# A change to a kernel

A Trainium2 kernel in raw Bass. Each change is traced through the code before it is run; then its result is given, and at the end why.

## The inputs

From the reference program:

~~~python
D_MODEL = 1024
BATCH = 1
SEQ = 1024
DEPTH = 1
GRID_W = 64
CTX_LEN = 256
N_MOD = 6
EPS = 1e-6
RW_HEAD_DIM = 64
RW_HEADS = (D_MODEL // 2) // RW_HEAD_DIM
RW_WIDTH = RW_HEADS * RW_HEAD_DIM
RW_DECAY_LORA = 64
RW_AAA_LORA = 64
RW_GATE_LORA = 128
RW_GN_EPS = 1e-5 * RW_HEAD_DIM
CONV_K = 3
HG_KEY_DIM = 64
HG_VAL_DIM = 64
HG_HEADS = (D_MODEL // 2) // HG_VAL_DIM
HG_KWIDTH = HG_HEADS * HG_KEY_DIM
HG_VWIDTH = HG_HEADS * HG_VAL_DIM
HG_CHUNK = 32
D_MIX = RW_WIDTH + HG_VWIDTH
IN_SPLITS = (RW_WIDTH, RW_WIDTH, RW_WIDTH, 2 * RW_DECAY_LORA, 2 * RW_AAA_LORA, RW_GATE_LORA,
             HG_KWIDTH, HG_KWIDTH, HG_KWIDTH, HG_VWIDTH, HG_VWIDTH)
P_IN = sum(IN_SPLITS)
N_EXPERTS = 64
N_GROUPS = 8
TOPK_GROUPS = 4
TOP_K = 8
D_EXPERT = D_MODEL // 4
D_SHARED = D_MODEL // 4
ROUTE_SCALE = 2.5
MOE_BLOCK = 256
CONV_WIDTH = 4
MIX_WIDTH = 2 * D_MODEL
ATT_HEAD_DIM = 64
ATT_WIDTH = MIX_WIDTH // 4
ATT_HEADS = ATT_WIDTH // ATT_HEAD_DIM
Q_BLOCK = 128
SSD_HEAD_DIM = 64
def setup_inputs(seed=0):
    out = dict(first_inputs(seed))
    for name, value in second_inputs(seed + 1).items():
        if name != "x":
            out[name + "_2"] = value
    return out
def setup_inputs(seed=0):
    import zlib
    import numpy as np
    out = dict(_drawn_inputs(seed))
    spreads = {}
    factors = {'rw_lnx_g': 2.978,
     'rw_lnx_b': 5.606,
     'hg_norm_g': 2.914,
     'q_norm_g_2': 8.0,
     'k_norm_g_2': 8.0,
     'ssd_conv_b_2': 3.518,
     'lru_b_a_2': 63.082,
     'lru_b_x_2': 29.348}
    for name, (base, spread) in spreads.items():
        noise = np.random.default_rng([zlib.crc32(name.encode()), seed]).standard_normal(out[name].shape)
        drawn = base * np.exp(spread * noise) if base else spread * noise
        out[name] = jnp.asarray(drawn.astype(out[name].dtype))
    for name, factor in factors.items():
        out[name] = (out[name] * factor).astype(out[name].dtype)
    return out
~~~

## The kernel

This version passes the check below. Parts that the changes do not touch are left out, as marked.

~~~python
from contextlib import ExitStack
import concourse.bass as bass
from concourse import mybir
import numpy as np
F32 = mybir.dt.float32
F32R = mybir.dt.float32r
BF16 = mybir.dt.bfloat16
I32 = mybir.dt.int32
U32 = mybir.dt.uint32
ALU = mybir.AluOpType
ACT = mybir.ActivationFunctionType
AX = mybir.AxisListType
P = 128
BANK = 512
D = 1024
KD = D // P
SEQ = 1024
CTX = 256
TOK = CTX + SEQ
GRID_W = 64
GRID_H = SEQ // GRID_W
HEAD = 64
HEADS = 8
WID = HEADS * HEAD
QT = WID // P
# ... lines 26 to 29 left out
HG_CHUNK = 32
HG_CHUNKS = TOK // HG_CHUNK
TILES = TOK // P
# ... lines 33 to 40 left out
N_EXPERTS = 64
# ... lines 42 to 46 left out
SSD_HEADS = 16
# ... lines 48 to 50 left out
SSD_CONV = SSD_WIDTH + 2 * SSD_GROUPS * SSD_STATE
SSD_CHUNKS = SEQ // P
CONV_WIDTH = 4
# ... lines 54 to 61 left out
def chunks(n, size=BANK):
# ... lines 63 to 73 left out
class Stage:
    def __init__(self, nc, name):
        self.nc, self.name, self.ctx, self.sems = nc, name, ExitStack(), []
    def __enter__(self):
        self.ctx.__enter__()
        self.ctx.enter_context(self.nc.allow_non_contiguous_dma(reason="columns of small parameters"))
# ... lines 80 to 82 left out
    def sb(self, name, shape, dt=F32):
        return self.ctx.enter_context(self.nc.sbuf_tensor(f"{self.name}_{name}", shape, dt))
    def psum(self, name, shape):
        return self.ctx.enter_context(self.nc.psum_tensor(f"{self.name}_{name}", shape, F32))
    def sem(self, name):
        self.sems.append(self.ctx.enter_context(self.nc.semaphore(f"{self.name}_{name}")))
        return self.sems[-1]
# ... lines 90 to 93 left out
        for sem in self.sems:
            self.nc.gpsimd.sem_clear(sem)
        self.nc.all_engine_barrier()
def column(ap, n=P):
    return ap.rearrange("(k p) -> p k", p=n)
def constant_tiles(nc, ctx):
    def sb(name, shape):
        return ctx.enter_context(nc.sbuf_tensor(name, shape, F32))
    return {
        "ident": sb("ident", [P, P]),
# ... lines 104 to 111 left out
    def keep(ap, pattern, base, mult, op=ALU.is_ge):
# ... lines 113 to 128 left out
    for half in range(2):
# ... lines 130 to 139 left out
        for half in range(2):
# ... lines 141 to 154 left out
def modulation(nc, consts, c, c_ctx, w_mod, b_mod, mods):
    GROUPS, APART, RING = 4, 32, 8
    PARTS = N_MOD * D // (GROUPS * BANK)
# ... lines 158 to 161 left out
        bias, res = st.sb("bias", [P, PARTS, BANK]), st.sb("res", [P, PARTS, BANK])
        ps = st.psum("ps", [P, 2, GROUPS, BANK])
# ... lines 164 to 214 left out
def project_first(nc, consts, x, cx, mods, norm_g, w, par, rw, hg):
# ... lines 216 to 220 left out
    PER = len(kinds)
# ... lines 222 to 230 left out
    RC, HC = HALF // RW_CHUNK, HALF // HG_CHUNK
# ... lines 232 to 234 left out
    with Stage(nc, "front") as st:
# ... lines 236 to 243 left out
        cols, taps = st.sb("cols", [P, QT, 8]), st.sb("taps", [P, QT, 3, 9])
        lb = st.sb("lb", [P, QT, 4, 2])
        reset = st.sb("reset", [P, 2, HALF])
        tot, htot = st.sb("tot", [P, 2, RC]), st.sb("htot", [P, 2, HC])
        ms = st.sb("ms", [P, 2, 4])
        ps = st.psum("ps", [P, 2, 2, BANK])
        aux = st.psum("aux", [P, 2, 2, BANK])
        rows_loaded, eps_made, once, lb_diff, lb_sig = (st.sem(n) for n in ("rows_loaded", "eps_made", "once", "lb_diff", "lb_sig"))
        x_ready = [st.sem(f"x_ready{u}") for u in range(2)]
        rooted, scaled, y_made, turned, high_made, low_made = (
            st.sem(n) for n in ("rooted", "scaled", "y_made", "turned", "high_made", "low_made"))
        w_ready = [st.sem(f"w_ready{u}") for u in range(2)]
        w_rounded, w_split, mm_done, evicted = (st.sem(n) for n in ("w_rounded", "w_split", "mm_done", "evicted"))
# ... lines 257 to 273 left out
        ONCE = 7 + 12 + 3 + 4
# ... lines 275 to 345 left out
            def params(j):
                if j == 1:
                    for u, name in ((W0, "w0"), (A0, "a0")):
                        for d in range(2):
                            sp.dma_start(cols[:, :, u + d], column(par[name][d])).then_inc(once, 16)
                    for u, name in ((KKC, "k_k"), (KA, "k_a"), (RK, "r_k")):
                        sp.dma_start(cols[:, :, u], column(par[name])).then_inc(once, 16)
                elif j == 2:
                    for u, name in enumerate(("w2", "a2", "g2")):
                        sp.dma_start(w2[:, u, :], par[name]).then_inc(once, 16)
                    for layer in range(2):
                        for d in range(2):
                            sp.dma_start(lb[:, :, layer, d], column(par["lb"][d, layer])).then_inc(once, 16)
                elif j >= 3:
                    for i in range(QT):
                        sp.dma_start(taps[:, i, j - 3, :], par["conv"][:, (j - 3) * WID + i * P:(j - 3) * WID + (i + 1) * P].rearrange("t p -> p t"))\
                            .then_inc(once, 16)
# ... lines 363 to 553 left out
            def factors(n, d):
                act.wait_ge(logs[d], n + 1)
                inc, exc, neg = (("cm0", "ex0", "ng0"), ("sw1", "ex1", "ng1"))[d]
                nc.scalar.activation(tot[:, d, :], by(b(("cm0", "cm1")[d]), RW_CHUNK)[:, :, RW_CHUNK - 1], ACT.Exp, scale=-C)
                nc.scalar.activation(b(neg), b(inc), ACT.Exp, scale=C)
                nc.scalar.activation(b(exc), b(exc), ACT.Exp, scale=-C)
                act.drain()
                nc.scalar.activation(b(inc), b(inc), ACT.Exp, scale=-C).then_inc(exps[d], 1)
# ... lines 562 to 660 left out
        def _(dve):
# ... lines 662 to 712 left out
            def factors(n, d):
                inc, exc, neg, sa, kd = (("cm0", "ex0", "ng0", "sa0", "kd0"), ("sw1", "ex1", "ng1", "sa1", "kd1"))[d]
                dve.wait_ge(exps[d], n + 1)
                nc.vector.scalar_tensor_tensor(b(exc), b("kk"), -1.0, b(exc), ALU.mult, ALU.mult)
                nc.vector.tensor_tensor(b(inc), b("rc"), b(inc), ALU.mult)
                nc.vector.tensor_tensor(b(sa), b(sa), b(neg), ALU.mult)
                dve.drain()
                nc.vector.tensor_tensor(b(neg), b(kd), b(neg), ALU.mult).then_inc(fac_made[d], 1)
# ... lines 721 to 833 left out
def last_of(ap, n):
    return ap.rearrange("p (h o) -> p h o", o=1).broadcast_to([ap.shape[0], ap.shape[1], n])
class Counts:
    def __init__(self, units, steps_of):
        self.at = {}
        for n in range(units):
            for name in steps_of(n):
                self.at[n, name] = len(self.at) + 1
# ... lines 842 to 848 stand in the diff
    LEVELS = 5
    OFFSET = 6
    A, R, B, K, V = 0, 1, 2, 0, 1
    with Stage(nc, "rwmix") as st:
        def each(name, shape):
            return [st.sb(f"{name}{u}", shape) for u in range(GROUPS)]
        src, kv = each("src", [P, 2, 3, 2, P]), each("kv", [P, 2, 2, 2, P])
# ... lines 856 to 867 left out
        tot = st.sb("tot", [P, GROUPS, 2, 2 * TILES])
        lnx, eps = st.sb("lnx", [P, 2, QT]), st.sb("eps", [P, 1])
        ps = [st.psum(f"ps{u}", [P, 2, BANK]) for u in range(GROUPS)]
        once, totals = st.sem("once"), st.sem("totals")
        loaded = [[st.sem(f"loaded{u}{z}") for z in range(2)] for u in range(GROUPS)]
# ... lines 873 to 943 left out
        def half(c):
            return slice(c * HEAD, (c + 1) * HEAD)
# ... lines 946 to 962 left out
        def _(sp):
            def load(n, u):
                z, rows = n % 2, slice(u * P, (u + 1) * P)
                PE.wait(sp, products[u], n - 2, "st1")
                for d in range(2):
                    a = tile_of(n, d)
                    tk = slice(a * P, (a + 1) * P)
                    sp.dma_start(src[u][:, z, :, d, :], rw["abrk"][d, 0:3, rows, tk].rearrange("j p t -> p j t"))\
                        .then_inc(loaded[u][z], 16)
                    for c in range(2):
                        tk = slice(a * P + c * HEAD, a * P + (c + 1) * HEAD)
                        sp.dma_start(kv[u][:, z, K, d, half(1 - c)], rw["k"][d, rows, tk]).then_inc(loaded[u][z], 16)
                        sp.dma_start(kv[u][:, z, V, d, half(1 - c)], rw["v"][rows, tk]).then_inc(loaded[u][z], 16)
# ... lines 976 to 981 left out
            def store(n, u):
                PO.wait(sp, by_pool[u], n + 1, "gate")
                for d in range(2):
                    sp.dma_start(mix[u * P:(u + 1) * P, latent_columns(n, d)], res[u][:, d * P:(d + 1) * P]).then_inc(stored[u], 16)
            load(0, 0)
            for d in range(2):
                sp.dma_start(tot[:, :, d, :], rw["tot"][d].rearrange("(u p) c -> p u c", p=P)).then_inc(totals, 16)
            for u in range(1, GROUPS):
                load(0, u)
            sp.dma_start(lnx[:, 0, :], column(par["lnx_g"])).then_inc(once, 16)
            sp.dma_start(lnx[:, 1, :], column(par["lnx_b"])).then_inc(once, 16)
            for n in range(1, TILES + 3):
                for u in range(GROUPS):
                    if second(n - 3):
                        store(n - 3, u)
                    if n < TILES:
# ... lines 998 to 1003 stand in the diff
        def _(pe):
            def body(n, p, u, b):
                z = n % 2
                x = src[u][:, z]
                def turned_inverse():
                    for e in range(2):
                        op = nc.tensor.transpose(b[:, 0, span(TT_AT + e * P, P)], T[u][:, 2 * e:2 * e + 2, :], consts["ident"][:, :])
                    return op
                if p == "turn":
                    pe.wait_ge(loaded[u][z], (n // 2 + 1) * (16 * LOADS))
# ... lines 1014 to 1016 left out
                            op = nc.tensor.transpose(b[:, bank, span(first + d * P, P)], rows[:, d], consts["ident"][:, :])
# ... lines 1018 to 1034 left out
                        op = nc.tensor.transpose(b[:, 0, span(TT_AT + e * P, P)], TT[u][:, e], consts["ident"][:, :])
# ... lines 1036 to 1108 left out
                        op = nc.tensor.transpose(b[:, 0, span(TT_AT + e * P, P)], yn[u][:, e, :], consts["ident"][:, :])
# ... lines 1110 to 1239 left out
        def _(pool):
            def body(n, p, u, b):
# ... lines 1242 to 1263 left out
                elif p[:2] == "as":
# ... lines 1265 to 1269 left out
                    if s == 0 or n < LAST:
                        pool.wait_ge(totals, 32)
                        for d in range(2):
                            a = 2 * tile_of(n, d) + chunk_of(s, d)
                            op = nc.gpsimd.tensor_tensor(faded[u][:, s, d, :], S[u][:, z, s, d, :],
                                                         tot[:, u, d, a:a + 1].broadcast_to([P, HEAD]), ALU.mult)
                        op.then_inc(by_pool[u], 1)
                elif p == "gate":
# ... lines 1278 to 1280 left out
                    nc.gpsimd.tensor_tensor(res[u][:, :], res[u][:, :], bg[u][:, y % 2, 0], ALU.add)
# ... lines 1282 to 1288 stand in the diff
    SECOND = FIRST + LAT_TILES
    def tile_of(n):
# ... lines 1291 to 1293 left out
        return CTX_TILES - 1 - r if r < CTX_TILES else TILES + CTX_TILES - 1 - r
    def quarter(d, c):
        return c if d == 0 else NC - 1 - c
    def turned_at(n):
        out = [("kh", n + 1)] if n + 1 < UNITS else []
        return out + ([("i", tile_of(n + 2))] if FIRST <= n + 2 < SECOND else [])
    events = [("i", 0), ("kh", 0), ("i", 1)]
    for n in range(UNITS):
        events += turned_at(n) + ([("sum", n - 1)] if n > SECOND else [])
    events.append(("sum", UNITS - 1))
# ... lines 1304 to 1311 stand in the diff
        scm = st.sb("scm", [P, 2, 2, QT, P])
# ... lines 1313 to 1326 stand in the diff
        block = st.block()
        def half(h):
            return slice(h * HEAD, (h + 1) * HEAD)
# ... lines 1330 to 1335 stand in the diff
            return slice(a, a + P)
# ... lines 1337 to 1339 left out
        def _(sp):
            def factors(r2, d):
# ... lines 1342 to 1359 stand in the diff
            for r2 in range(2, TILES // 2):
                for d in range(2):
                    if r2 == 2:
                        sp.wait_ge(kv_ready, 2 + d + 1)
                    else:
                        sp.wait_ge(o_ready, 4 * (r2 - 2) + 2 + d - FIRST + 1)
                    factors(r2, d)
            for n in range(SECOND, UNITS):
                sp.wait_ge(made, n - SECOND + 1)
                sp.dma_start(mix[WID:2 * WID, latent(n)].rearrange("(j p) t -> p j t", p=P), yacc[:, :, latent(n)]).then_inc(stored, 16)
            sp.wait_ge(stored, 16 * (UNITS - SECOND))
        @block.tensor
        def _(pe):
            def turn(e):
                kind, n = e
                if kind == "i":
                    pe.wait_ge(i_loaded[0 if n < CTX_TILES else 1], 16)
                    cols = ii[:, :, n * P:(n + 1) * P]
                else:
                    r2, d = n // 4, n % 2
                    pe.wait_ge(loaded[d][r2 % 2], 16 if r2 == 0 else 64 * ((r2 + 1) // 2) + (16 if r2 % 2 == 0 else 0))
                    cols = part(n, "kh")
# ... lines 1382 to 1384 left out
                    op = nc.tensor.transpose(turns[:, j * P:(j + 1) * P], cols[:, j, :], consts["ident"][:, :])
# ... lines 1386 to 1395 left out
            def contributions(n):
# ... lines 1397 to 1400 left out
                for j in range(QT):
                    for w in range(NC):
                        tk = slice(w * HG_CHUNK, (w + 1) * HG_CHUNK)
# ... lines 1404 to 1541 left out
        ps = st.psum("ps", [P, 2, 2, BANK])
# ... lines 1543 to 1644 left out
        rw = st.sb("rw", [P, KD, N_EXPERTS])
# ... lines 1646 to 1650 left out
        top, tot = st.sb("top", [P, 8]), st.sb("tot", [P, 2])
        before, base = st.sb("before", [P, P]), st.sb("base", [P, N_EXPERTS])
# ... lines 1653 to 1657 left out
        ps, pt = tb["ps"], st.psum("pt", [P, 2, BANK])
# ... lines 1659 to 1951 left out
SPOTS = 4
# ... lines 1953 to 1958 left out
IN_FLIGHT = 8
EXPERTS_AHEAD = 4
# ... lines 1961 to 1985 left out
        row = st.sb("row", [P, SPOTS], U32)
# ... lines 1987 to 1990 left out
        loaded, gu_ready, sg_ready, hid_ready, y_ready, y_used = (
            st.sem(n) for n in ("loaded", "gu_ready", "sg_ready", "hid_ready", "y_ready", "y_used"))
# ... lines 1993 to 2006 left out
                    sp.sem_inc(tb["loaded"][e], 16)
# ... lines 2008 to 2051 left out
                op = nc.tensor.transpose(own_row[:, j * P:(j + 1) * P], own[:, 0, j:j + 1], consts["ident"][:, :])
# ... lines 2053 to 2063 left out
                    nc.tensor.transpose(place_rows, places[:, :], consts["ident"][:, :]).then_inc(places_turned, 1)
# ... lines 2065 to 2132 left out
def routed_experts(nc, consts, yn, tb, routed, gain, total):
# ... lines 2134 to 2139 left out
    KC = KD // CH
# ... lines 2141 to 2143 left out
    with Stage(nc, "routed") as st:
# ... lines 2145 to 2160 left out
        loaded = tb["loaded"]
# ... lines 2162 to 2249 left out
        def _(pe):
# ... lines 2251 to 2261 left out
            def up(j, b):
# ... lines 2263 to 2266 left out
                for c in range(CH):
                    copies(up_step(j, c))
                    for k in range(c * KC, (c + 1) * KC):
                        cols = slice((k - c * KC) * BANK, (k - c * KC + 1) * BANK)
# ... lines 2271 to 2274 left out
            def down(j, b):
# ... lines 2276 to 2279 left out
                for m in range(MT):
                    copies(down_step(j, m))
                    at = place_of(0, m) if ends(j) else place_of(b + 1, CH + m)
                    for h in range(2):
                        cols = slice(h * BANK, (h + 1) * BANK)
# ... lines 2285 to 2299 left out
                    op = nc.tensor.transpose(p_h[:, k * P:(k + 1) * P], hid[:, k * P:(k + 1) * P], consts["ident"][:, :])
# ... lines 2301 to 2426 left out
def first_block(nc, consts, i, s):
    mods, mix = s["mods"], s["mix"]
    rw, hg = s["rw"], s["hg"]
    modulation(nc, consts, i["c"], i["c_ctx"], i["w_mod"], i["b_mod"], mods)
    project_first(nc, consts, i["x"][0], i["ctx"][0], mods, i["norm1_g"][0], i["w_in"][0], {
        "conv": i["rw_conv"][0].rearrange("y x c -> (y x) c"), "w0": i["rw_w0"][0], "a0": i["rw_a0"][0],
# ... lines 2433 to 2440 stand in the diff
    gain = mods[0:1, 5 * D:6 * D]
    with ExitStack() as ctx:
        def sb(name, shape, dt=F32):
            return ctx.enter_context(nc.sbuf_tensor("moe_" + name, shape, dt))
        tb = {"slots": sb("slots", [P, QUADS + 4, 2]), "owner": sb("owner", [1, SPOTS * OWNERS], I32),
              "done": sb("done", [1, N_EXPERTS], I32), "counts": sb("counts", [P, N_EXPERTS]), "tok": sb("tok", [P, LAT_TILES]),
              "to": sb("to", [P, LAT_TILES * TOP_K], U32),
              "sent": [ctx.enter_context(nc.semaphore(f"rows_sent{u}")) for u in range(IN_FLIGHT)],
              "placed": ctx.enter_context(nc.semaphore("rows_placed")), "xg": sb("xg", [P, 2, D + N_EXPERTS]),
              "idx": [sb(f"idx{b}", [P, 1], U32) for b in range(4)], "idx_made": ctx.enter_context(nc.semaphore("idx_made")),
              "scattered": [ctx.enter_context(nc.semaphore(f"scattered{u}")) for u in range(2)],
              "gathered": [ctx.enter_context(nc.semaphore(f"gathered{u}")) for u in range(2)]}
# ... lines 2453 to 2459 left out
        tb["sh_loaded"] = ctx.enter_context(nc.semaphore("sh_loaded"))
        tb["loaded"] = [ctx.enter_context(nc.semaphore(f"exp_loaded{w}")) for w in range(EXPERTS_AHEAD)]
        with nc.psum_tensor("moe_ps", [P, 2, 2, BANK], F32) as ps:
# ... lines 2463 to 2487 left out
def attention(nc, consts, proj, at, mix, next_loads):
    KC = HEAD + 4
# ... lines 2490 to 2508 left out
        after = st.sb("after", [P, P])
# ... lines 2510 to 2569 left out
                    op = nc.tensor.transpose(large[:, i % 2, t * P:(t + 1) * P], vf[i][:, t * P:(t + 1) * P], consts["ident"][:, :])
# ... lines 2571 to 2639 left out
            nc.vector.tensor_copy(ident_b[:, :], consts["ident"][:, :])
# ... lines 2641 to 2677 left out
    def __init__(self, nc, ctx):
        def sb(name, shape):
            return ctx.enter_context(nc.sbuf_tensor("ssd_" + name, shape, F32))
        XT = SSD_WIDTH // P
        self.row, self.bc = sb("row0", [P, SSD_HEADS, 2 * P]), sb("bc0", [P, 2, SSD_GROUPS, 2 * P])
        self.xf, self.zf = sb("xf0", [P, XT, 2 * P]), sb("zf0", [P, XT, 2 * P])
        self.da = sb("da", [SSD_HEADS, 2, SEQ])
        self.dskip, self.ng = sb("dskip", [P, XT]), sb("ng", [P, XT])
        self.rows_loaded, self.x_loaded, self.z_loaded, self.da_loaded, self.small = (
            ctx.enter_context(nc.semaphore("ssd_" + n)) for n in ("rows_loaded0", "x_loaded0", "z_loaded0", "da_loaded", "small"))
        self.sems = [self.rows_loaded, self.x_loaded, self.z_loaded, self.da_loaded, self.small]
    def load(self, sp, proj, par, sd):
        sp.dma_start(self.da[:, 0, :], sd["dt"]).then_inc(self.da_loaded, 16)
        sp.dma_start(self.da[:, 1, :], sd["acs"]).then_inc(self.da_loaded, 16)
        ssd_load_x(sp, self.xf, sd, 0).then_inc(self.x_loaded, 16)
        for j in range(2):
            ssd_load_bc(sp, self.bc, sd, 0, j).then_inc(self.rows_loaded, 16)
        ssd_load_row(sp, self.row, sd, 0).then_inc(self.rows_loaded, 16)
        for h in range(2):
            sp.dma_start(self.dskip[h * HEAD:(h + 1) * HEAD, :], par["d"].rearrange("(o j h) -> o j h", o=1, h=2)[:, :, h]
                         .broadcast_to([HEAD, SSD_WIDTH // P])).then_inc(self.small, 16)
        sp.dma_start(self.ng[:, :], column(par["norm_g"])).then_inc(self.small, 16)
        ssd_load_z(sp, self.zf, proj, 0).then_inc(self.z_loaded, 16)
# ... lines 2701 to 2714 left out
        xf, zf, bc, row = ([t, st.sb(n, t.shape)] for n, t in (("xf1", first.xf), ("zf1", first.zf), ("bc1", first.bc), ("row1", first.row)))
        da, dskip, ng = first.da, first.dskip, first.ng
# ... lines 2717 to 2726 left out
        eps = st.sb("eps", [P, 1])
        px, py, pst = (st.psum(n, [P, 2, BANK]) for n in ("px", "py", "pst"))
# ... lines 2729 to 2903 left out
                op = nc.vector.tensor_scalar(skip[:, j, :], consts["ident"][:, :], dskip[:, j:j + 1], None, ALU.mult)
# ... lines 2905 to 2960 left out
def project_second(nc, consts, total, last_g, h, norm_g, w, par, proj, at, sd, mix):
# ... lines 2962 to 2964 left out
    XB = SSD_CONV // P
# ... lines 2966 to 2973 left out
    DT0 = 32
    FT = DT0 + SSD_HEADS
    parts = chunks(SEQ)
    with Stage(nc, "pre") as st:
# ... lines 2978 to 2988 left out
        gi, th, inv, root, decay, hl = buf
# ... lines 2990 to 3006 stand in the diff
        x_squared, xg_made, squared, mean, rooted, inverted, h_made, y_made, turned, high_made, low_made = (
# ... lines 3008 to 3010 left out
        w_split, mm_done, evicted = st.sem("w_split"), st.sem("mm_done"), st.sem("evicted")
# ... lines 3012 to 3018 left out
# ... lines 3019 to 3025 stand in the diff
                return order[s - lag][1]
            return None
        def qk_at_step(s, lag):
            for j, kind in enumerate(("q", "k")):
# ... lines 3030 to 3035 left out
        def _(sp):
            def weights(s):
                kind, i, row = order[s]
# ... lines 3039 to 3041 left out
                if kind == "small":
                    sp.wait_ge(zeroed, 1)
# ... lines 3044 to 3046 left out
                else:
                    sp.dma_start(wt[:, u], w[:, row:row + P].rearrange("(k p) m -> p k m", p=P)).then_inc(w_ready[u], 16)
            def stores(s):
# ... lines 3050 to 3056 left out
                if s - 3 in plain:
                    c = plain.index(s - 3)
                    row = order[s - 3][2]
                    sp.wait_ge(evicted, s - 2)
                    sp.dma_start(proj[row:row + P, :], xv[:, c % 2, :]).then_inc(plain_sent[c % 2], 16)
# ... lines 3062 to 3076 left out
                if i is not None:
                    sp.wait_ge(l_made, i + 1)
                    sp.dma_start(mix[WID + SSD_WIDTH + i * P:WID + SSD_WIDTH + (i + 1) * P, :], hl[:, :]).then_inc(l_sent, 16)
# ... lines 3080 to 3107 stand in the diff
                    .then_inc(rows_loaded[j], 16)
            sums_of(1)
            for t in range(LAT_TILES + 1):
# ... lines 3111 to 3123 stand in the diff
                stores(s)
# ... lines 3125 to 3127 left out
            for u in range(2):
                sp.wait_ge(plain_sent[u], 16 * (len(plain) // 2))
                sp.wait_ge(xbc_sent[u], 16 * (XB // 2))
# ... lines 3131 to 3138 stand in the diff
                nc.gpsimd.tensor_tensor(parts_t[t % 2][2], parts_t[t % 2][2], parts_t[t % 2][3], ALU.add).then_inc(paired, 1)
# ... lines 3140 to 3150 left out
        def _(pe):
# ... lines 3152 to 3158 left out
            def sums_of(t):
                pe.wait_ge(parts_ready[t % 2], 16 * SPOTS * (t // 2 + 1))
                for a in range(2):
                    if t >= 1:
                        pe.wait_ge(xg_made, 2 * t - 1 + a)
                    for j in range(SPOTS - 1):
                        if j == 2:
                            pe.wait_ge(paired, t + 1)
                        op = nc.tensor.matmul(ps[:, a, BANK:2 * BANK], consts["ident"][:, :], parts_t[t % 2][j][:, a * BANK:(a + 1) * BANK],
# ... lines 3168 to 3170 left out
            sums_of(1)
# ... lines 3172 to 3177 stand in the diff
                    product(t - 6, *parts[0])
# ... lines 3179 to 3181 left out
                for k in range(KD):
                    op = nc.tensor.transpose(aux[:, t % 2, k * P:(k + 1) * P], yb[:, t % 2, k * P:(k + 1) * P], consts["ident"][:, :])
# ... lines 3184 to 3186 left out
            for s in range(N):
                pe.wait_ge(w_split, s + 1)
                if s >= 2:
                    pe.wait_ge(evicted, s - 1)
# ... lines 3191 to 3201 left out
                i = at_step(s, "xl", 1)
# ... lines 3203 to 3208 stand in the diff
                    for j in range(2):
                        for a, n in parts:
                            op = nc.tensor.matmul(aux[:, j, a:a + n], lw[:, i, j, :], xc[:, a:a + n], start=True, stop=True)
                    op.then_inc(gates_ready, 1)
# ... lines 3213 to 3218 stand in the diff
                        act.wait_ge(summed, 2 * t + a + 1)
                        act.drain()
                        nc.scalar.activation(xl[:, a * BANK:(a + 1) * BANK], ps[:, a, BANK:2 * BANK], ACT.Square, scale=D ** -0.5,
# ... lines 3222 to 3227 left out
                if t >= 2:
                    act.wait_ge(turned, t - 1)
                    nc.scalar.copy(a_high[:, :, (t - 2) * P:(t - 1) * P], aux[:, t % 2, :].rearrange("p (k t) -> p k t", k=KD))\
                        .then_inc(high_made, 1)
                if t < LAT_TILES:
                    act.wait_ge(inverted, t + 1)
# ... lines 3234 to 3245 stand in the diff
                m = qk_at_step(s, 2)
# ... lines 3247 to 3250 left out
                if m is not None:
# ... lines 3252 to 3254 left out
                    nc.scalar.copy(qk_high[m % 2], xq[m % 4][:, :]).then_inc(qk_rounded, 1)
                i = at_step(s, "xl", 2)
                if i is not None:
# ... lines 3258 to 3264 left out
                    nc.scalar.activation(th[:, :], aux[:, 0, :], ACT.Sigmoid, bias=lcols[:, 1, i:i + 1]).then_inc(gates_read, 1)
# ... lines 3266 to 3275 left out
                kind, i, _ = order[s]
# ... lines 3277 to 3284 stand in the diff
                    m = 2 * i + (kind == "k")
# ... lines 3286 to 3291 left out
                    nc.scalar.copy(xq[b][:, :], src).then_inc(evicted, 1)
                elif kind == "xl":
                    if i >= 1:
                        act.wait_ge(l_conv, i)
                    nc.scalar.copy(xl[:, :], src).then_inc(evicted, 1)
                elif kind == "zl":
                    if i >= 1:
                        act.wait_ge(l_made, i)
                    nc.scalar.activation(z[:, :], src, ACT.Silu).then_inc(evicted, 1)
                elif kind == "xbc":
# ... lines 3302 to 3305 left out
                    nc.scalar.copy(xb[:, i % 2, :], src).then_inc(evicted, 1)
# ... lines 3307 to 3312 left out
        def _(dve):
# ... lines 3314 to 3318 left out
            for t in range(LAT_TILES):
# ... lines 3320 to 3322 left out
                for a in range(2):
                    cols = slice(a * BANK, (a + 1) * BANK)
                    dve.wait_ge(x_squared, 2 * t + a + 1)
                    nc.vector.tensor_tensor(xv[:, u, cols], ps[:, a, BANK:2 * BANK], last_row[:, cols], ALU.mult).then_inc(xg_made, 1)
# ... lines 3327 to 3340 left out
            for t in range(LAT_TILES - 3, LAT_TILES):
# ... lines 3342 to 3354 stand in the diff
                log1p(nc, dve, ft[:, 3, :], ft[:, 1, :], ft[:, 4, :], ft[:, 5, :])
# ... lines 3356 to 3358 left out
# ... lines 3359 to 3365 stand in the diff
                nc.vector.tensor_copy(high, f[:, 3, :])
# ... lines 3367 to 3372 left out
            def queries_keys(m):
# ... lines 3374 to 3380 left out
                dve.wait_ge(evicted, step[("q", "k")[j], i] + 1)
# ... lines 3382 to 3433 left out
def second_block(nc, consts, i, s, out):
    h, proj, mix = s["h"], s["proj2"], s["mix2"]
# ... lines 3436 to 3448 left out
def two_blocks(nc, i, out):
    def dram(name, shape):
        return nc.dram_tensor(name, shape, F32, kind="Internal").ap()
    rw = {"abrk": dram("rw_abrk", (2, 4, WID, TOK)), "bg": dram("rw_bg", (2, WID, SEQ))}
    for j, n in enumerate(("a", "r", "b", "k")):
        rw[n] = rw["abrk"][:, j]
# ... lines 3455 to 3457 left out
    hg = {n: dram("hg_" + n, (2, WID, TOK)) for n in ("qs", "ks", "qc", "kh")}
# ... lines 3459 to 3471 left out
        consts = constant_tiles(nc, ctx)
# ... lines 3473 to 3480 left out
_OUTS = [((1, SEQ, D), "float32")]
def kernel(**inputs):
# ... lines 3483 to 3492 left out
    shape, dtype = _OUTS[0]
# ... lines 3494 to 3497 left out
~~~

## The check

Each version is built for the chip and then run in the instruction-level simulator with its race detector on. The run must end, and the outputs must be finite and agree with the reference within bounds. A version can fail by a data race, a semaphore race, a deadlock, NaN or inf, wrong values, a read of memory that it has not written, or a refusal by the build. The simulator fills memory that was never written with NaN and refuses most reads of bytes that still belong to an earlier tile. The race detector takes semaphore waits and drains, with what follows from them, as order. Queue order serves between TensorE's matmuls and transposes, except in the row-tile case below; on another engine it does not order a compute instruction's write after an earlier compute instruction's read, whatever the distance. It also counts as data races, when nothing orders them, two engines on one PSUM bank and 32-partition quadrant, reads included; two matmuls from different row tiles of one tiling mode into one bank and quadrant; and two Pool instructions in which different Q7 cores both read or both write the same 16 partitions, the cores being counted from each operand's start partition. A wait on an engine's compute instruction covers its earlier compute instructions. Most reads of SBUF or PSUM bytes last written under another tensor's name are refused, padding included.

## Change 1, to the kernel above

~~~diff
--- before.py
+++ after.py
@@ -842,7 +842,7 @@
     def wait(self, eng, sem, n, name):
         if n >= 0:
             eng.wait_ge(sem, self.at[n, name])
-def rwkv_mix(nc, consts, rw, par, mix):
+def rwkv_mix(nc, consts, rw, par, mix, next_loads):
     GROUPS = QT
     LAST = TILES - 1
     MASK_AFTER, MASK_FROM, MASK_LEVEL = 0, 1, 2
@@ -998,6 +998,8 @@
                         load(n, u)
                     if second(n - 1) and n - 1 < TILES:
                         load_gates(n - 1, u)
+                if n == TILES:
+                    next_loads(sp)
             for u in range(GROUPS):
                 sp.wait_ge(stored[u], 32 * (LAT_TILES // 2))
         @block.tensor
@@ -1282,7 +1284,27 @@
                     pool.drain()
                     nc.gpsimd.tensor_tensor(res[u][:, :], res[u][:, :], bg[u][:, y % 2, 1], ALU.mult).then_inc(by_pool[u], 1)
             interleaved(body)
-def hgrn_mix(nc, consts, hg, par, mix):
+class HgFirst:
+    def __init__(self, nc, ctx):
+        def sb(name, shape):
+            return ctx.enter_context(nc.sbuf_tensor("hgfirst_" + name, shape, F32))
+        def sem(name):
+            return ctx.enter_context(nc.semaphore("hgfirst_" + name))
+        self.kh, self.ii = sb("kh", [P, 2, QT, 2 * P]), sb("ii", [P, QT, TOK])
+        self.tot, self.ng = sb("tot", [P, 2, QT, HG_CHUNKS]), sb("ng", [P, 1])
+        self.once = sem("once")
+        self.i_loaded = [sem(f"i_loaded{u}") for u in range(2)]
+        self.loaded = [[sem(f"loaded{d}{u}") for u in range(2)] for d in range(2)]
+    def load(self, sp, hg, norm_g):
+        for d in range(2):
+            sp.dma_start(self.kh[:, d], hg["kh"][d, :, 0:CTX].rearrange("(j p) t -> p j t", p=P)).then_inc(self.loaded[d][0], 16)
+        sp.dma_start(self.ii[:, :, 0:CTX], hg["i"][:, 0:CTX].rearrange("(j p) t -> p j t", p=P)).then_inc(self.i_loaded[0], 16)
+        for d in range(2):
+            sp.dma_start(self.tot[:, d], hg["tot"][d].rearrange("(j p) c -> p j c", p=P)).then_inc(self.once, 16)
+        for h in range(2):
+            sp.dma_start(self.ng[h * HEAD:(h + 1) * HEAD, :], norm_g.rearrange("(p o) -> p o", o=1)).then_inc(self.once, 16)
+        sp.dma_start(self.ii[:, :, CTX:TOK], hg["i"][:, CTX:TOK].rearrange("(j p) t -> p j t", p=P)).then_inc(self.i_loaded[1], 16)
+def hgrn_mix(nc, consts, begun, hg, mix):
     NC = P // HG_CHUNK
     UNITS = 2 * TILES
     FIRST = 2 * CTX_TILES
@@ -1304,8 +1326,7 @@
     event = {e: k for k, e in enumerate(events)}
     with Stage(nc, "hgmix") as st:
         src = [st.sb(f"src{d}", [P, 2, 4, QT, 2 * P]) for d in range(2)]
-        tot = st.sb("tot", [P, 2, QT, HG_CHUNKS])
-        ii = st.sb("ii", [P, QT, TOK])
+        tot, ii, ng = begun.tot, begun.ii, begun.ng
         g = st.sb("g", [P, QT, SEQ])
         rows = st.sb("rows", [P, TILES, WID])
         kht = st.sb("kht", [P, 2, WID])
@@ -1313,14 +1334,14 @@
         s = [st.sb(f"s{d}", [P, 2 * NC, QT, HEAD]) for d in range(2)]
         yacc = st.sb("yacc", [P, QT, SEQ])
         sq = st.sb("sq", [P, 2, QT, P])
-        ng, eps = st.sb("ng", [P, 1]), st.sb("eps", [P, 1])
+        eps = st.sb("eps", [P, 1])
         kv = st.psum("kv", [P, NC, BANK])
         turns = st.psum("turns", [P, BANK])
         sc = st.psum("sc", [P, 2, BANK])
         po = st.psum("po", [P, BANK])
-        once, g_loaded, eps_made = st.sem("once"), st.sem("g_loaded"), st.sem("eps_made")
-        i_loaded = [st.sem(f"i_loaded{u}") for u in range(2)]
-        loaded = [[st.sem(f"loaded{d}{u}") for u in range(2)] for d in range(2)]
+        g_loaded, eps_made = st.sem("g_loaded"), st.sem("eps_made")
+        once, i_loaded, loaded = begun.once, begun.i_loaded, begun.loaded
+        st.sems.extend([once] + i_loaded + loaded[0] + loaded[1])
         turned, turns_read, scored, masked, kv_ready, states, o_ready, o_copied, o_added, squared, rooted, made, stored = (
             st.sem(n) for n in ("turned", "turns_read", "scored", "masked", "kv_ready", "states", "o_ready", "o_copied", "o_added",
                                 "squared", "rooted", "made", "stored"))
@@ -1330,6 +1351,8 @@
         def part(n, name):
             r, d = n // 2, n % 2
             inner = r % 2 if d == 0 else 1 - r % 2
+            if r < 2:
+                return begun.kh[:, d, :, inner * P:(inner + 1) * P]
             return src[d][:, r // 2 % 2, ("kh", "qs", "ks", "qc").index(name), :, inner * P:(inner + 1) * P]
         def latent(n):
             a = tile_of(n) * P - CTX
@@ -1342,18 +1365,8 @@
                 first = min(tile_of(4 * r2 + d), tile_of(4 * r2 + 2 + d)) * P
                 tk = slice(first, first + 2 * P)
                 for k, name in enumerate(("kh", "qs", "ks", "qc")):
-                    if r2 or k == 0:
-                        sp.dma_start(src[d][:, r2 % 2, k], hg[name][d, :, tk].rearrange("(j p) t -> p j t", p=P))\
-                            .then_inc(loaded[d][r2 % 2], 16)
-            for d in range(2):
-                factors(0, d)
-                if d == 0:
-                    sp.dma_start(ii[:, :, 0:CTX], hg["i"][:, 0:CTX].rearrange("(j p) t -> p j t", p=P)).then_inc(i_loaded[0], 16)
-            for d in range(2):
-                sp.dma_start(tot[:, d], hg["tot"][d].rearrange("(j p) c -> p j c", p=P)).then_inc(once, 16)
-            for h in range(2):
-                sp.dma_start(ng[half(h), :], par["norm_g"].rearrange("(p o) -> p o", o=1)).then_inc(once, 16)
-            sp.dma_start(ii[:, :, CTX:TOK], hg["i"][:, CTX:TOK].rearrange("(j p) t -> p j t", p=P)).then_inc(i_loaded[1], 16)
+                    sp.dma_start(src[d][:, r2 % 2, k], hg[name][d, :, tk].rearrange("(j p) t -> p j t", p=P))\
+                        .then_inc(loaded[d][r2 % 2], 16)
             for d in range(2):
                 factors(1, d)
             sp.dma_start(g[:], hg["g"].rearrange("(j p) t -> p j t", p=P)).then_inc(g_loaded, 16)
@@ -2433,8 +2446,12 @@
         "k_k": i["rw_k_k"][0], "k_a": i["rw_k_a"][0], "r_k": i["rw_r_k"][0].rearrange("h d -> (h d)"),
         "w2": i["rw_w2"][0].rearrange("d r c -> (d r) c"), "a2": i["rw_a2"][0].rearrange("d r c -> (d r) c"),
         "g2": i["rw_g2"][0], "lb": i["hg_lb_logits"]}, rw, hg)
-    rwkv_mix(nc, consts, rw, {"lnx_g": i["rw_lnx_g"][0], "lnx_b": i["rw_lnx_b"][0]}, mix)
-    hgrn_mix(nc, consts, hg, {"norm_g": i["hg_norm_g"][0]}, mix)
+    with ExitStack() as ctx:
+        begun = HgFirst(nc, ctx)
+        def next_loads(sp):
+            begun.load(sp, hg, i["hg_norm_g"][0])
+        rwkv_mix(nc, consts, rw, {"lnx_g": i["rw_lnx_g"][0], "lnx_b": i["rw_lnx_b"][0]}, mix, next_loads)
+        hgrn_mix(nc, consts, begun, hg, mix)
     moe_block(nc, consts, i, s)
 def moe_block(nc, consts, i, s):
     mods = s["mods"]
@@ -2990,17 +3007,26 @@
         wide = st.sb("wide", [P, 6, SEQ])
         ft = wide[0:FT]
         parts_t = [[buf[j][:, :] for j in range(4)], [wide[:, j, :] for j in range(4)]]
-        fcol = st.sb("fcol", [FT, 4])
+        rate = st.sb("rate", [FT, 1])
         g_all = st.sb("g_all", [P, D])
         ms = st.sb("ms", [P, 2, 8])
         gcol = st.sb("gcol", [P, 2])
-        xtaps, xbias = st.sb("xtaps", [P, XB, CONV_WIDTH]), st.sb("xbias", [P, XB])
-        ltaps, lcols = st.sb("ltaps", [P, QT, CONV_WIDTH]), st.sb("lcols", [P, 3, QT])
+        ROWS = CONV_WIDTH * (XB + QT) + XB + 4 * QT + 4
+        prow, cols = st.sb("prow", [ROWS, P]), st.sb("cols", [P, ROWS])
+        at_l, at_b = CONV_WIDTH * XB, CONV_WIDTH * (XB + QT)
+        xtaps = cols[:, 0:at_l].rearrange("p (t n) -> p n t", t=CONV_WIDTH)
+        ltaps = cols[:, at_l:at_b].rearrange("p (t n) -> p n t", t=CONV_WIDTH)
+        xbias = cols[:, at_b:at_b + XB]
+        lcols = cols[:, at_b + XB:at_b + XB + 3 * QT].rearrange("p (j n) -> p j n", j=3)
+        lam_row = cols[:, ROWS - 4 - QT:ROWS - 4]
+        q_col, k_col = cols[:, ROWS - 4:ROWS - 3], cols[:, ROWS - 3:ROWS - 2]
+        f_col, a_col = cols[0:FT, ROWS - 2:ROWS - 1], cols[0:FT, ROWS - 1:ROWS]
         lw = st.sb("lw", [P, QT, 2, P])
         lam = st.sb("lam", [P, 6, QT])
         ps = st.psum("ps", [P, 2, 2 * BANK])
         aux = st.psum("aux", [P, 2, 2 * BANK])
-        once, lam_loaded, zeroed = st.sem("once"), st.sem("lam_loaded"), st.sem("zeroed")
+        rows_zeroed, params_loaded, cols_turned, cols_made = (st.sem(n) for n in ("rows_zeroed", "params_loaded", "cols_turned", "cols_made"))
+        lw_loaded, zeroed, scaled = st.sem("lw_loaded"), st.sem("zeroed"), st.sem("scaled")
         rows_loaded, paired = [st.sem(f"rows_loaded{j}") for j in range(2)], st.sem("paired")
         parts_ready, summed = [st.sem(f"parts_ready{u}") for u in range(2)], st.sem("summed")
         h_sent = [st.sem(f"h_sent{u}") for u in range(4)]
@@ -3019,7 +3045,7 @@
         lam_abs, lam_made, l_conv, gates_ready, gates_read, gates_made, l_made, l_sent = (
             st.sem(n) for n in ("lam_abs", "lam_made", "l_conv", "gates_ready", "gates_read", "gates_made", "l_made", "l_sent"))
         block = st.block()
-        ONCE = 4 + 2 + 1 + XB + 1 + QT + 3 + 4 * QT
+        PARAMS = 2 + 1 + 4 + 4 + 3
         M = 2 * QT
         def at_step(s, kind, lag=0):
             if 0 <= s - lag < N and order[s - lag][0] == kind:
@@ -3080,28 +3106,32 @@
             def sums_of(t):
                 for j in range(SPOTS):
                     sp.dma_start(parts_t[t % 2][j], total[j * PART + t * P:j * PART + (t + 1) * P, :]).then_inc(parts_ready[t % 2], 16)
+            def param(row, n, value, a=0):
+                size = value.shape[-1]
+                sp.dma_start(prow[row:row + n, a:a + size], value).then_inc(params_loaded, 16)
             def params(t):
                 if t == 0:
-                    sp.dma_start(lam[:, 0, :], column(par["lam"])).then_inc(lam_loaded, 16)
+                    sp.wait_ge(rows_zeroed, 1)
+                    param(0, at_l, par["conv_w"].rearrange("t (n p) -> (t n) p", p=P))
+                    param(at_l, CONV_WIDTH * QT, par["l_conv_w"].rearrange("t (n p) -> (t n) p", p=P))
+                    param(at_b, XB, par["conv_b"].rearrange("(n p) -> n p", p=P))
+                    for j, name in enumerate(("l_conv_b", "b_a")):
+                        param(at_b + XB + j * QT, QT, par[name].rearrange("(n p) -> n p", p=P))
+                elif t == 1:
+                    for j, name in enumerate(("b_x", "lam")):
+                        param(at_b + XB + (j + 2) * QT, QT, par[name].rearrange("(n p) -> n p", p=P))
                     for j, name in enumerate(("q_g", "k_g")):
                         for hh in range(2):
-                            sp.dma_start(gcol[hh * HEAD:(hh + 1) * HEAD, j:j + 1], par[name].rearrange("(p o) -> p o", o=1))\
-                                .then_inc(once, 16)
-                    sp.dma_start(fcol[0:HEADS, 0:1], par["f_b"].rearrange("(p o) -> p o", o=1)).then_inc(once, 16)
-                    for j, name in enumerate(("dt_bias", "a_log")):
-                        sp.dma_start(fcol[DT0:FT, j:j + 1], par[name].rearrange("(p o) -> p o", o=1)).then_inc(once, 16)
-                    sp.dma_start(xbias[:, :], column(par["conv_b"])).then_inc(once, 16)
-                    for j, name in enumerate(("l_conv_b", "b_a", "b_x")):
-                        sp.dma_start(lcols[:, j, :], column(par[name])).then_inc(once, 16)
-                elif t <= QT:
-                    i = t - 1
-                    for n in range(XB // QT * i, XB // QT * (i + 1)):
-                        sp.dma_start(xtaps[:, n, :], par["conv_w"][:, n * P:(n + 1) * P].rearrange("t p -> p t")).then_inc(once, 16)
-                    sp.dma_start(ltaps[:, i, :], par["l_conv_w"][:, i * P:(i + 1) * P].rearrange("t p -> p t")).then_inc(once, 16)
+                            param(ROWS - 4 + j, 1, par[name].rearrange("(o p) -> o p", o=1), hh * HEAD)
+                elif t == 2:
+                    for row, name, a in ((ROWS - 2, "f_b", 0), (ROWS - 2, "dt_bias", DT0), (ROWS - 1, "a_log", DT0)):
+                        param(row, 1, par[name].rearrange("(o p) -> o p", o=1), a)
+                else:
+                    sp.wait_ge(zeroed, 1)
                     for j, name in enumerate(("w_a", "w_x")):
                         for b in range(2):
-                            sp.dma_start(lw[b * HEAD:(b + 1) * HEAD, i, j, b * HEAD:(b + 1) * HEAD], par[name][2 * i + b])\
-                                .then_inc(once, 16)
+                            sp.dma_start(lw[b * HEAD:(b + 1) * HEAD, :, j, b * HEAD:(b + 1) * HEAD],
+                                         par[name].rearrange("(i b) r c -> b r i c", b=2)[b]).then_inc(lw_loaded, 16)
             sums_of(0)
             for j, row in enumerate((last_g, norm_g)):
                 sp.dma_start((last_row, g_all)[j][:, :], row.rearrange("(o e) -> o e", o=1).broadcast_to([P, D]))\
@@ -3111,13 +3141,13 @@
                 if t + 2 < LAT_TILES:
                     sp.wait_ge(summed, 2 * t + 2)
                     sums_of(t + 2)
+                if t < 4:
+                    params(t)
                 if t in (3, 4):
                     weights(t - 3)
                 if t >= 1:
                     sp.wait_ge(h_made, t)
                     sp.dma_start(h[(t - 1) * P:t * P, :], h_t[(t - 1) % 4]).then_inc(h_sent[(t - 1) % 4], 16)
-                if t >= 4:
-                    params(t - 4)
             for s in range(N + 8):
                 if 2 <= s < N:
                     weights(s)
@@ -3131,8 +3161,8 @@
             sp.wait_ge(l_sent, 16 * QT)
         @block.gpsimd
         def _(pool):
+            nc.gpsimd.memset(prow[:, :], 0.0).then_inc(rows_zeroed, 1)
             nc.gpsimd.memset(wt[:, 0], 0.0)
-            nc.gpsimd.memset(fcol[:, :], 0.0)
             nc.gpsimd.memset(lw[:], 0.0).then_inc(zeroed, 1)
             def pair(t):
                 pool.wait_ge(parts_ready[t % 2], 16 * SPOTS * (t // 2 + 1))
@@ -3172,6 +3202,11 @@
             for t in range(LAT_TILES):
                 if t + 2 < LAT_TILES:
                     sums_of(t + 2)
+                if t == 4:
+                    pe.wait_ge(params_loaded, 16 * PARAMS)
+                    nc.tensor.transpose(ps[:, 1, 0:ROWS], prow[:, :], consts["ident"][0:ROWS, 0:ROWS]).then_inc(cols_turned, 1)
+                if t == 7:
+                    pe.wait_ge(cols_made, 1)
                 if t in (6, 7):
                     pe.wait_ge(w_split, t - 5)
                     pe.wait_ge(low_made, LAT_TILES // 2)
@@ -3203,6 +3238,7 @@
                 if i is not None:
                     pe.wait_ge(l_conv, i + 1)
                     if i == 0:
+                        pe.wait_ge(lw_loaded, 64)
                         pe.wait_ge(guarded, M)
                     else:
                         pe.wait_ge(gates_read, i)
@@ -3213,6 +3249,9 @@
         @block.scalar
         def _(act):
             for t in range(LAT_TILES + 2):
+                if t == 6:
+                    act.wait_ge(cols_turned, 1)
+                    nc.scalar.copy(cols[:, :], ps[:, 1, 0:ROWS]).then_inc(cols_made, 1)
                 if t < LAT_TILES:
                     u = t % 2
                     for a in range(2):
@@ -3234,12 +3273,11 @@
                     if t >= 4:
                         act.wait_ge(h_sent[t % 4], 16)
                     nc.scalar.activation(h_t[t % 4], xv[:, u, :], ACT.Copy, scale=ms[:, u, 4:5]).then_inc(h_made, 1)
-            act.wait_ge(lam_loaded, 16)
-            nc.scalar.activation(lam[:, 1, :], lam[:, 0, :], ACT.Abs)
+            act.wait_ge(cols_made, 1)
+            nc.scalar.activation(lam[:, 1, :], lam_row, ACT.Abs)
             act.drain()
             nc.scalar.activation(lam[:, 1, :], lam[:, 1, :], ACT.Exp, scale=-1.0).then_inc(lam_abs, 1)
-            act.wait_ge(once, 16 * ONCE)
-            nc.scalar.activation(fcol[DT0:FT, 2:3], fcol[DT0:FT, 1:2], ACT.Exp)
+            nc.scalar.activation(rate[DT0:FT, 0:1], a_col[DT0:FT], ACT.Exp)
             for u in range(4):
                 act.wait_ge(h_sent[u], 16 * (LAT_TILES // 4))
             for s in range(N + 2):
@@ -3277,8 +3315,8 @@
                 src = ps[:, s % 2, :]
                 act.wait_ge(mm_done, s + 1)
                 if kind == "small":
-                    nc.scalar.activation(ft[:, 1, :], src[0:FT], ACT.Abs, bias=fcol[:, 0:1])
-                    nc.scalar.activation(ft[:, 2, :], src[0:FT], ACT.Identity, bias=fcol[:, 0:1]).then_inc(evicted, 1)
+                    nc.scalar.activation(ft[:, 1, :], src[0:FT], ACT.Abs, bias=f_col)
+                    nc.scalar.activation(ft[:, 2, :], src[0:FT], ACT.Identity, bias=f_col).then_inc(evicted, 1)
                     act.drain()
                     nc.scalar.activation(ft[:, 1, :], ft[:, 1, :], ACT.Exp, scale=-1.0).then_inc(f_abs, 1)
                 elif kind in ("q", "k"):
@@ -3342,13 +3380,15 @@
                 low(t)
             dve.wait_ge(lam_abs, 1)
             log1p(nc, dve, lam[:, 2, :], lam[:, 1, :], lam[:, 3, :], lam[:, 4, :])
-            nc.vector.tensor_scalar(lam[:, 3, :], lam[:, 0, :], -1.0, 0.0, ALU.mult, ALU.max)
+            nc.vector.tensor_scalar(lam[:, 3, :], lam_row, -1.0, 0.0, ALU.mult, ALU.max)
             dve.drain()
             nc.vector.tensor_tensor(lam[:, 4, :], lam[:, 3, :], lam[:, 2, :], ALU.add)
             dve.drain()
             nc.vector.tensor_scalar(lam[:, 5, :], lam[:, 4, :], 4.0, None, ALU.mult).then_inc(lam_made, 1)
-            dve.wait_ge(once, 16 * ONCE)
-            nc.vector.tensor_scalar(gcol[:, 0:1], gcol[:, 0:1], HEAD ** -0.5, None, ALU.mult)
+            dve.wait_ge(cols_made, 1)
+            nc.vector.tensor_scalar(gcol[:, 0:1], q_col, HEAD ** -0.5, None, ALU.mult)
+            nc.vector.tensor_copy(gcol[:, 1:2], k_col).then_inc(scaled, 1)
+            dve.wait_ge(scaled, 1)
             def gates_and_steps():
                 f, t = ft[0:HEADS], ft[DT0:FT]
                 dve.wait_ge(f_abs, 1)
@@ -3359,7 +3399,7 @@
                 nc.vector.memset(t[:, 5, :], 1.0)
                 dve.drain()
                 nc.vector.memset(t[:, 5, :].rearrange("p (c t) -> p c t", t=P)[:, :, 0:1], 0.0)
-                nc.vector.tensor_scalar(t[:, 4, :], t[:, 3, :], fcol[DT0:FT, 2:3], -1.0, ALU.mult, ALU.mult)
+                nc.vector.tensor_scalar(t[:, 4, :], t[:, 3, :], rate[DT0:FT, 0:1], -1.0, ALU.mult, ALU.mult)
                 nc.vector.tensor_tensor_scan(f[:, 3, :], f[:, 4, :], f[:, 5, :], 0.0, ALU.mult, ALU.add)
                 dve.drain()
                 high, low = f[:, 0, :].bitcast(F32R), f[:, 1, :].bitcast(F32R)
~~~

### Trace

1. Hunks in the diff's order.
   - `rwkv_mix` takes `next_loads` and calls it on SP at `n == TILES`.
   - `HgFirst` holds `kh`, `ii`, `tot`, `ng` and 7 semaphores, filled by `load`.
   - `hgrn_mix` borrows these, extends `st.sems`, and `part` returns `begun.kh` for `r < 2`. `factors` always moves four names, and the first loads are removed.
   - `first_block` opens an ExitStack around both stages.
   - `project_second`: `fcol`, the old taps and `once` give way to `prow`, `cols`, `rate` and new semaphores. Parameters come as rows, are transposed into `ps[:, 1, 0:ROWS]` and copied to `cols`. `lw` has its own semaphore, and readers change to `lam_row`, `q_col`, `k_col`, `f_col`, `a_col`.

2. Is `next_loads` reached? The loop is `range(1, TILES + 3)`, n = 1..12, and TILES = 10, so it is called once, at n = 10. It issues kh for d = 0,1 (16 on each `loaded[d][0]`), ii's first part (16 on `i_loaded[0]`), two tot and two ng (64 on `once`), and ii's rest (16 on `i_loaded[1]`). The removed code gave the same amounts. The sources in `hg` come from the front stage, not from rwmix.

3. Can the transfers in flight across rwmix's end meet a clear? That exit clears `self.sems` of rwmix only; the begun semaphores join the list in hgmix. Their storage comes from the outer ExitStack, so rwmix's tensors cannot overlap it, and hgmix's cannot either. They are cleared at hgmix's end. PE waits on `i_loaded` and `loaded` are printed; the wait on `once` is in left-out lines, with unchanged count. The `ng` column is issued inside a Stage, which has entered `allow_non_contiguous_dma`.

4. Does `begun.kh` hold what units 0..3 read? For r2 = 0 the old `first` was min of two context tiles, 0, so `tk` was 0:256, the same as `0:CTX`. `inner` is r % 2 for d = 0 and 1 - r % 2 for d = 1: r = 0, d = 1 takes tile 1, which matches `tile_of` = CTX_TILES - 1 - 0. Only kh was loaded for r2 = 0 before, so no other name has a source at n < 4. Closed.

5. Do the `loaded` counts still fit? PE waits 16 for r2 = 0. For r2 = 1 it waits 64 on `loaded[d][1]`, four DMAs from `factors(1, d)`. For r2 = 2 it waits 64*1 + 16 = 80 on `loaded[d][0]`: 16 from begun and 64 from `factors(2, d)`. For r2 = 4: 64*2 + 16 = 144. `factors(2, d)` still waits `kv_ready` 3 + d, after unit 2 + d was turned, so no early increment can satisfy the 16.

6. Space. rwmix gains 8192 + 20480 + 1280 + 4 bytes per partition, about 30 KB; hgmix gains the 8192 of kh. Printed hgmix tiles are src 65536, g 16384, rows 20480, kht 4096, scm 8192, s 16384, yacc 16384, sq 4096, plus begun: about 181 KB without constants and left-out tiles. The rwmix total cannot be formed, since most of its tiles are left out. This remains a residual risk.

7. Row layout of `prow`. XB was cut by `XB // QT` and had to be a multiple of 4; the SSD width alone is 8 blocks. With XB = 12, ROWS = 64 + 12 + 16 + 4 = 96; with XB = 16 it is 116. Both fit 128 partitions. For 12: conv taps 0..47, l taps 48..63, xbias 64..75, lcols 76..87, lam 88..91, q 92, k 93, f 94, a 95. `lam_row` is ROWS - 8 = 88 on. `b_x` goes to (0 + 2)*QT and `lam` to (1 + 2)*QT past 76: 84 and 88, right. Taps are stored as row t*XB + n and viewed by "p (t n) -> p n t", so `xtaps[:, n, t]` is the same value as before.

8. Small columns. Row 94 has f_b at 0..7 and dt_bias at 32..47, zeros elsewhere; row 95 has a_log at 32..47. `f_col` then equals the old `fcol[:, 0:1]`. q and k gains are each placed at offsets 0 and 64 of their row, both halves filled.

9. Is `PARAMS` right? t = 0 gives 1 + 1 + 1 + 2 = 5; t = 1 gives 2 + 4 = 6; t = 2 gives 3. Total 14 = 2 + 1 + 4 + 4 + 3. All follow `sp.wait_ge(rows_zeroed, 1)` against the memset, and their destinations are disjoint. Every byte of `prow` is written by the memset, so the transpose reads nothing unwritten.

10. The transpose: input [96, 128], identity [96, 96], output [128, 96] fp32, inside one bank. `ps` is [P, 2, 1024], four banks; `ps[:, 1, 0:ROWS]` is the third. `sums_of` uses `ps[:, a, BANK:2*BANK]`, the second and fourth. Could a product hit the third while ACT reads? `src = ps[:, s % 2, :]` shows product 0 (t = 6) in the first bank and product 1 (t = 7) in the third. At t = 7 PE first does `pe.wait_ge(cols_made, 1)`. ACT's copy follows `cols_turned`. No accumulation of another group is open in that bank, so clearing its written-bits does no harm.

11. Does this close a waiting cycle? PE at t = 4 first does `sums_of(6)`, needing `xg_made` 12, hence ACT's t = 5 squares, which precede ACT's new wait at t = 6. ACT at t = 5 needs `turned` 4, from PE t = 3. PE then needs 14 DMAs from SP t = 0..2; SP t = 2 needs `summed` 6 (PE t = 0) and earlier `h_made`. SP t = 3 waits `zeroed`, from Pool's opening memsets. SP t = 4 issues tile 6 after `summed` 10, PE t = 2. ACT t = 6 then gets `cols_turned` from PE t = 4, and PE t = 7 gets `cols_made`. No cycle.

12. Readers of `cols`. ACT wrote it and waits `cols_made` itself before the lam Abs and the Exp into `rate`. DVE's first new read, `lam_row`, precedes its own `cols_made` wait, but follows `dve.wait_ge(lam_abs, 1)`, which ACT raises after its wait on `cols_made`. Later DVE reads follow the direct wait. `rate` is read after `f_abs`, a later ACT instruction than the Exp.

13. `gcol`: two DVE writes to different columns, then `scaled` and a DVE wait on it. The Trainium skill's VectorE page says queue order does not make a same-engine read-after-write safe; the wait supplies the order. Any ACT use of `gcol` would be in left-out lines.

14. `lw`: Pool memsets it, SP waits `zeroed`, four DMAs raise `lw_loaded` to 64, and PE waits 64 at i = 0 before the gate matmuls. The view "(i b) r c -> b r i c" at b gives [64, QT, 64], matching the destination and the old block 2i + b. `once` no longer orders `lw`, but this wait replaces it.

15. Could the Python name `cols` shadow? DVE binds its own local slice and uses only the views; the printed ACT lines never assign `cols`, so `cols[:, :]` is the tensor. Left-out ACT lines cannot be checked.

16. Weighing: no fault was found. The riskiest access is the transpose into the bank of product 1, closed by `pe.wait_ge(cols_made, 1)` at t = 7. Next is the early hgrn load across a stage end, closed by separate storage and semaphores cleared only in hgmix. What remains open is the rwmix space and the left-out readers. The forecast is a pass.

Verdict before the run: it passes the check (chance of passing: 83 in 100).

### Result

The version passed the check. It also gave the right result on a Trainium2 chip.

## Why change 1 passed

A near version deadlocked:

~~~text
DeadlockException: Deadlock detected!
simulate(): machine quiescent with 36 timeline(s) still parked — deadlock:
  core 0 I-80195: parked on SemWait { wait: SyncWait { sync_type: semaphore, id: 197, ant_name: Some("pre_h_made"), wait_mode: sem_ge_imm, wait_value: Some(6), wait_reg: None }, receive_overhead_ns: 0 }
  core 0 I-80439: parked on SemWait { wait: SyncWait { sync_type: semaphore, id: 192, ant_name: Some("pre_w_ready0"), wait_mode: sem_ge_imm, wait_value: Some(48), wait_reg: None }, receive_overhead_ns: 8 }
[cut]
~~~

From that version to this one:

~~~diff
--- before.py
+++ after.py
@@ -3250,5 +3250,5 @@
         def _(act):
             for t in range(LAT_TILES + 2):
-                if t == 5:
+                if t == 6:
                     act.wait_ge(cols_turned, 1)
                     nc.scalar.copy(cols[:, :], ps[:, 1, 0:ROWS]).then_inc(cols_made, 1)
~~~

The fragile place is the position of ACT's new wait in its loop. PE at t = 4 runs `sums_of(t + 2)`, that is `sums_of(6)`, before the new transpose. That call waits for `xg_made` 11 and 12. DVE makes those at its t = 5 after `x_squared` 11 and 12, which ACT's two squares of t = 5 supply. The passing line `if t == 6:` puts `act.wait_ge(cols_turned, 1)` after those squares, so PE gets through `sums_of(6)`, issues the transpose and raises `cols_turned`.

With `if t == 5:` ACT waits for `cols_turned` before the squares of t = 5. PE then waits for `xg_made` 11, DVE for `x_squared` 11, and ACT for the transpose that PE has not issued. The message prints an instruction parked on `pre_h_made` at 6, a count that stalled ACT no longer makes; it names no engine, but the wait fits SP's `sp.wait_ge(h_made, t)` at t = 6. It also prints an instruction parked on `pre_w_ready0` at 48, likely behind SP in the same stall. The three-way cycle is read from the code, since the printed part of the message does not name it.

The bank of the copy is kept free by `pe.wait_ge(cols_made, 1)` at t = 7, ahead of `product(1, ...)` into `ps[:, 1]`. The deciding rule comes from the code: each engine's stream meets its waits in program order.

The trace in hindsight. The forecast was right. Step 11 decided it: it names `sums_of(6)`, "needing xg_made 12", and the squares of t = 5 ahead of the wait at t = 6. That is exactly the edge the near version reverses. Recounted: 5 + 6 + 3 = 14 parameter transfers, `loaded` at 80 and 144, and 181508 bytes for the hgmix tiles of step 6. Step 6 left the rwmix total open and step 15 the unseen ACT lines; the pass settles both. Step 7 took XB as 12 or 16 because its constants are left out, and both fit in 128 rows. Steps 3 and 13 also left readers in unprinted lines.

To carry over. When a one-off transpose and its copy are put into running loops on two engines, check that the copying engine has already issued everything the transposing engine awaits before that transpose, counting any step by which its loop runs ahead.
